# A change to a kernel

A Trainium2 kernel in Tile for eight cores. Each change is traced through the code before it is run; then its result is given, and at the end why.

## The reference

~~~python
import jax, jax.numpy as jnp
from jax import lax
import numpy as np
D_MODEL = 1024
BATCH = 1
SEQ = 1024
DEPTH = 1
CHUNK = 64
Q_BLOCK = 128
POOL_WIDTH = D_MODEL // 2
POOL_WINDOWS = (2, 4, 8, 16)
N_POOL_GROUPS = len(POOL_WINDOWS)
POOL_GROUP = POOL_WIDTH // N_POOL_GROUPS
SB_HEAD_DIM = 64
SB_HEADS = (D_MODEL // 2) // SB_HEAD_DIM
SB_WIDTH = SB_HEADS * SB_HEAD_DIM
IN_WIDTH = POOL_WIDTH + 3 * SB_WIDTH
N_BRANCHES = 2
D_FF = 4 * D_MODEL
RMS_EPS = 1e-6
kernel_name = "hybrid_pool_stickbreak_block"
def rmsnorm(x, gain):
    xf = x.astype(jnp.float32)
    y = xf * lax.rsqrt(jnp.mean(xf * xf, axis=-1, keepdims=True) + RMS_EPS)
    return (y * gain.astype(jnp.float32)).astype(x.dtype)
def multiscale_pool(u, w_pool_mix, pool_scale):
    S = u.shape[1]
    uf = u.astype(jnp.float32)
    cs = jnp.concatenate([jnp.zeros_like(uf[:, :1]), jnp.cumsum(uf, axis=1)], axis=1)
    hi = jnp.arange(S) + 1
    outs = []
    for g, w in enumerate(POOL_WINDOWS):
        c0, c1 = g * POOL_GROUP, (g + 1) * POOL_GROUP
        lo = jnp.maximum(hi - w, 0)
        csg = cs[:, :, c0:c1]
        win_sum = csg[:, hi] - csg[:, lo]
        count = (hi - lo).astype(jnp.float32)[None, :, None]
        pooled = win_sum / count - uf[:, :, c0:c1]
        outs.append(jnp.einsum('bsc,cd->bsd', pooled.astype(u.dtype), w_pool_mix[g]))
    y = jnp.concatenate(outs, axis=-1)
    return y * pool_scale
def stick_breaking_attention(q, k, v):
    S = q.shape[2]
    scale = SB_HEAD_DIM ** -0.5
    outs = []
    for blk in range(S // Q_BLOCK):
        t0, t1 = blk * Q_BLOCK, (blk + 1) * Q_BLOCK
        qb, kb, vb = q[:, :, t0:t1], k[:, :, :t1], v[:, :, :t1]
        z = jnp.einsum('bhqd,bhkd->bhqk', qb, kb).astype(jnp.float32) * scale
        mask = jnp.arange(t1)[None, :] < jnp.arange(t0, t1)[:, None]
        log_1mb = jnp.where(mask, jax.nn.log_sigmoid(-z), 0.0)
        tail = lax.cumsum(log_1mb, axis=3, reverse=True) - log_1mb
        attn = jnp.where(mask, jnp.exp(jax.nn.log_sigmoid(z) + tail), 0.0)
        outs.append(jnp.einsum('bhqk,bhkd->bhqd', attn.astype(vb.dtype), vb))
    return jnp.concatenate(outs, axis=2)
def setup_float32(seed: int = 0) -> dict:
    key = jax.random.key(0)
    ks = jax.random.split(key, 20)
    f32 = jnp.float32
    nrm = lambda k, shape, fan_in: jax.random.normal(k, shape, f32) * (fan_in ** -0.5)
    gain = lambda k, n: 1.0 + 0.02 * jax.random.normal(k, (n,), f32)
    return {
        "x": jax.random.normal(ks[0], (BATCH, SEQ, D_MODEL), f32),
        "g_pre_mix": gain(ks[1], D_MODEL),
        "w_in": nrm(ks[2], (D_MODEL, IN_WIDTH), D_MODEL),
        "w_pool_mix": nrm(ks[3], (N_POOL_GROUPS, POOL_GROUP, POOL_GROUP), POOL_GROUP),
        "pool_scale": gain(ks[4], POOL_WIDTH),
        "w_br_pool": nrm(ks[5], (POOL_WIDTH, D_MODEL), POOL_WIDTH),
        "w_br_sb": nrm(ks[6], (SB_WIDTH, D_MODEL), SB_WIDTH),
        "w_gate": nrm(ks[7], (D_MODEL, N_BRANCHES * D_MODEL), D_MODEL),
        "b_gate": 0.01 * jax.random.normal(ks[8], (N_BRANCHES * D_MODEL,), f32),
        "w_out": nrm(ks[9], (D_MODEL, D_MODEL), D_MODEL),
        "g_post_mix": gain(ks[10], D_MODEL),
        "g_pre_mlp": gain(ks[11], D_MODEL),
        "w_up": nrm(ks[12], (D_MODEL, D_FF), D_MODEL),
        "w_down": nrm(ks[13], (D_FF, D_MODEL), D_FF),
        "g_post_mlp": gain(ks[14], D_MODEL),
    }
def reference_float32(x, g_pre_mix, w_in, w_pool_mix, pool_scale, w_br_pool, w_br_sb,
              w_gate, b_gate, w_out, g_post_mix, g_pre_mlp, w_up, w_down, g_post_mlp):
    B, S, _ = x.shape
    for _layer in range(DEPTH):
        h = rmsnorm(x, g_pre_mix)
        proj = jnp.einsum('bsd,de->bse', h, w_in)
        u_pool = proj[..., :POOL_WIDTH]
        qkv = proj[..., POOL_WIDTH:].reshape(B, S, 3, SB_HEADS, SB_HEAD_DIM)
        q, k, v = (jnp.transpose(qkv[:, :, i], (0, 2, 1, 3)) for i in range(3))
        y_pool = jnp.einsum('bsc,cd->bsd', multiscale_pool(u_pool, w_pool_mix, pool_scale), w_br_pool)
        o_sb = stick_breaking_attention(q, k, v)
        o_sb = jnp.transpose(o_sb, (0, 2, 1, 3)).reshape(B, S, SB_WIDTH)
        y_sb = jnp.einsum('bsc,cd->bsd', o_sb, w_br_sb)
        gates = jax.nn.sigmoid(jnp.einsum('bsd,de->bse', h, w_gate) + b_gate)
        merged = gates[..., :D_MODEL] * y_pool + gates[..., D_MODEL:] * y_sb
        mix = jnp.einsum('bsd,de->bse', merged, w_out)
        x = x + rmsnorm(mix, g_post_mix)
        h2 = rmsnorm(x, g_pre_mlp)
        a = jnp.square(jax.nn.relu(jnp.einsum('bsd,df->bsf', h2, w_up)))
        ff = jnp.einsum('bsf,fd->bsd', a, w_down)
        x = x + rmsnorm(ff, g_post_mlp)
    return x
_drawn_inputs = setup_float32
def setup_float32(seed=0):
    import zlib
    import numpy as np
    out = dict(_drawn_inputs(seed))
    spreads = {}
    factors = {'g_pre_mix': 3.071,
     'pool_scale': 13.29,
     'b_gate': 23.428,
     'g_post_mix': 10.557,
     'g_pre_mlp': 37.414,
     'g_post_mlp': 60.537}
    for name, (base, spread) in spreads.items():
        noise = np.random.default_rng([zlib.crc32(name.encode()), seed]).standard_normal(out[name].shape)
        drawn = base * np.exp(spread * noise) if base else spread * noise
        out[name] = __import__('jax').numpy.asarray(drawn.astype(out[name].dtype))
    for name, factor in factors.items():
        out[name] = (out[name] * factor).astype(out[name].dtype)
    return out
def setup_inputs():
    return {k: jnp.asarray(v).astype(jnp.bfloat16) for k, v in setup_float32(0).items()}
def reference(**inputs):
    out = reference_float32(**{k: v.astype(jnp.float32) for k, v in inputs.items()})
    return jax.tree.map(lambda v: v.astype(jnp.bfloat16), out)
~~~

## The kernel

This version passes the check below.

~~~python
import functools
import ml_dtypes
import numpy as np
from concourse import bass, mybir
from concourse.libnrt import (
    TRN2_NUM_CORES_PER_NODE,
    PhysicalAddress,
    get_dma_mask_from_physical,
    logical_to_physical_core_id,
)
from concourse.kernels.custom_comms.operand import DstId, remote_transfer
BF = mybir.dt.bfloat16
FH = mybir.dt.float16
F32 = mybir.dt.float32
FR = mybir.dt.float32r
ACT = mybir.ActivationFunctionType
ALU = mybir.AluOpType
GROUPS = [list(range(8))]
NODE = TRN2_NUM_CORES_PER_NODE
EPS = 1e-6
WINDOWS = (2, 4, 8, 16)
def input_shard_spec():
    return {
        "w_up": (None, "hbm"),
        "w_down": ("hbm", None),
    }
@functools.cache
def _phys(node_id_4):
    return [logical_to_physical_core_id(lg, node_id_4, trn_type="TRN2") for lg in range(NODE)]
def _peers(arm):
    lg = arm.logical
    base = lg - lg % 8
    return _phys(arm.node_id_4)[base:base + 8], lg % 8
def _pick(mask, n, taken):
    es = [e for e in range(16) if (mask & ~taken) >> e & 1][:n]
    assert len(es) == n
    return sum(1 << e for e in es)
@functools.cache
def _spread(me, peers):
    masks = {p: get_dma_mask_from_physical(me, p) for p in peers}
    cross = 0xFFFF
    for m in masks.values():
        cross &= m
    out, taken = {}, 0
    for p in sorted(peers, key=lambda p: bin(masks[p]).count("1")):
        m = masks[p]
        if bin(m).count("1") == 16:
            m = m & ~cross
        out[p] = _pick(m, 2, taken)
        taken |= out[p]
    return out
@functools.cache
def _pair_plan(node_id_4):
    phys_of = [logical_to_physical_core_id(lg, node_id_4, trn_type="TRN2") for lg in range(NODE)]
    out = {}
    for lg, ps in enumerate(phys_of):
        pd = phys_of[lg ^ 1]
        out[ps] = (pd, get_dma_mask_from_physical(ps, pd))
    return out
def _bands():
    t = np.arange(128)
    d = t[None, :] - t[:, None]
    tab = np.zeros((8, 128, 3, 128), np.float32)
    for c in range(8):
        w = WINDOWS[c // 2]
        eye = (d == 0).astype(np.float32)
        near = ((d >= 0) & (d < w)).astype(np.float32)
        tab[c, :, 0] = near / w - eye
        tab[c, :, 1] = ((d + 128 < w) & (d + 128 >= 0)) / w
        tab[c, :, 2] = near / np.minimum(t + 1, w)[None, :] - eye
    return tab.astype(np.float16)
def kernel(tc, ins, outs):
    nc = tc.nc
    x2 = ins["x"][0]
    out = outs[0][0]
    eye = np.eye(128)
    ki, qi = np.arange(128)[:, None], np.arange(128)[None, :]
    c_id16 = nc.inline_tensor(eye.astype(np.float16), name="c_id16")
    cb = np.stack([eye, np.where(ki < qi, 0.0, -1e30)], 1).astype(ml_dtypes.bfloat16)
    c_b = nc.inline_tensor(np.ascontiguousarray(cb), name="c_b")
    tri = np.stack([-(ki >= qi).astype(np.float32), -np.ones((128, 128), np.float32), eye.astype(np.float32)], 1)
    c_tri = nc.inline_tensor(np.ascontiguousarray(tri), name="c_tri")
    c_band = nc.inline_tensor(_bands(), name="c_band")
    sp = nc.sync.partition_id()
    vp = nc.vector.partition_id()
    POOL = [mybir.EngineType.Pool]
    with (
        tc.sbuf_pool(name="const", bufs=1) as cp,
        tc.sbuf_pool(name="wts", bufs=1) as wp,
        tc.sbuf_pool(name="work", bufs=1) as wk,
        tc.sbuf_pool(name="rg", bufs=1) as rg,
        tc.tile_pool(name="psA", bufs=4, space=bass.MemoryType.PSUM) as psA,
        tc.tile_pool(name="psG", bufs=2, space=bass.MemoryType.PSUM) as psG,
        tc.tile_pool(name="psT", bufs=2, space=bass.MemoryType.PSUM) as psT,
    ):
        class Region:
            def __init__(self, base, size):
                self.base, self.size, self.at, self.tags = base, size, base, {}
            def tile(self, shape, dt, name, tag=None, bufs=1):
                n = int(np.prod(shape[1:])) * (2 if dt in (BF, FH) else 4)
                n = (n + 31) // 32 * 32
                if tag in self.tags:
                    off = self.tags[tag]
                else:
                    off = self.at
                    self.at += n * bufs
                    assert self.at <= self.base + self.size, (name, self.at - self.base, self.size)
                    if tag:
                        self.tags[tag] = off
                kw = dict(tag=tag) if tag else {}
                return rg.tile(list(shape), dt, name=name, offset=off, bufs=bufs, **kw)
            def again(self):
                return Region(self.base, self.size)
        KB = 1024
        early = Region(0, 48 * KB)
        attn = Region(48 * KB, 40 * KB - 256)
        gate = Region(88 * KB - 256, 32 * KB)
        def ps(dt=F32, shape=(128, 512)):
            return psA.tile(list(shape), dt, name="ps", tag="ps")
        def pg_(dt=F32, shape=(128, 512)):
            return psG.tile(list(shape), dt, name="pg", tag="pg")
        def psacc(dt=F32, shape=(128, 512)):
            return psT.tile(list(shape), dt, name="acc", tag="acc")
        cbt = cp.tile([128, 2, 128], BF, name="cbt")
        idb, mask = cbt[:, 0, :], cbt[:, 1, :]
        gpre = cp.tile([128, 8], BF, name="gpre")
        nc.scalar.dma_start(out=gpre[:], in_=ins["g_pre_mix"][:].rearrange("(k p) -> p k", p=128))
        id16 = cp.tile([128, 128], FH, name="id16")
        nc.scalar.dma_start(out=id16[:], in_=c_id16[:, :])
        nc.scalar.dma_start(out=cbt[:], in_=c_b[:, :, :])
        xb = []
        for j in range(4):
            t = early.tile([128, 1024], BF, name=f"xb{j}")
            nc.sync.dma_start(out=t[:], in_=x2[bass.ds((sp % 2) * 128 + 256 * j, 128), :])
            xb.append(t)
        wraw = early.tile([128, 8, 256], BF, name="wraw")
        for i in range(4):
            off = sp * 64 + (0 if i == 3 else 512 * (i + 1))
            nc.sync.dma_start(
                out=wraw[:, :, i * 64:(i + 1) * 64],
                in_=ins["w_in"][:, bass.ds(off, 64)].rearrange("(k p) c -> p k c", p=128),
            )
        trit = cp.tile([128, 3, 128], FR, name="trit")
        band = cp.tile([128, 3, 128], FH, name="band")
        bg = cp.tile([128, 16], BF, name="bg")
        psc = cp.tile([128, 4], BF, name="psc")
        gpl = cp.tile([128, 8], BF, name="gpl")
        qT = wk.tile([128, 1024], FH, name="qT")
        kT = wk.tile([128, 1024], FH, name="kT")
        order = mybir.DependencyInfo(mybir.DependencyClass.NoSync, mybir.DependencyReason.DATA)
        idle = cp.tile([128, 128], FH, name="idle")
        nc.gpsimd.memset(idle[:], 0.0)
        warm = psacc()
        def keep_warm(n, after=None):
            for _ in range(n):
                w_ = nc.tensor.matmul(warm[:, 0:128], lhsT=idle[:], rhs=idle[:], start=True, stop=True)
                if after is not None:
                    tc.add_manual_dep(w_.ins, after.ins.name, order, reason="between transposes")
        keep_warm(42)
        epsc = cp.tile([128, 2], F32, name="epsc")
        nc.gpsimd.memset(epsc[:, 0:1], EPS)
        nc.gpsimd.memset(epsc[:, 1:2], float(np.log(0.5)))
        def exchange(dst, body, total, sem=0):
            with tc.collective(replica_groups=GROUPS, shared_outs=[dst], sems=2) as cc:
                passed = cc.remote_sem_update_broadcast(cc.sems[1]).ins
                for arm in tc.SwitchCoreId(POOL, n=2 * NODE):
                    body(cc, arm)
                if total is not None:
                    cc.wait_inc(cc.sems[0], total, acquire=[dst])
                return cc.wait_inc(cc.sems[1], passed.remote_sem_inc(), acquire=[dst])
        def all_to_all(dst, src):
            def body(cc, arm):
                peers, me = _peers(arm)
                eng = _spread(int(arm) % NODE, tuple(peers))
                lo = 64 * (me % 2)
                cc.remote_dma_fused([
                    remote_transfer(dst_ids=[DstId(rid=arm.pa.rid, pnc=PhysicalAddress.from_phys(p).pnc)],
                                    dma_engine_mask=eng[p], remote_sem=cc.sems[0].sem,
                                    src=src[:, s, :], dst=dst[lo:lo + 64, me // 2, :])
                    for s, p in enumerate(peers)
                ])
            return exchange(dst[:], body, 16)
        def pair_send(dst, src):
            def body(cc, arm):
                pd, msk = _pair_plan(arm.node_id_4)[int(arm) % NODE]
                assert msk == 0xFFFF
                cc.remote_dma_fused([
                    remote_transfer(dst_ids=[DstId(rid=arm.pa.rid, pnc=PhysicalAddress.from_phys(pd).pnc)],
                                    dma_engine_mask=msk, remote_sem=cc.sems[0].sem, src=src, dst=dst)
                ])
            return exchange(dst, body, 16)
        gpre32 = cp.tile([128, 8], F32, name="gpre32")
        nc.gpsimd.tensor_copy(out=gpre32[:], in_=gpre[:])
        bg32 = cp.tile([128, 16], F32, name="bg32")
        psc32 = cp.tile([128, 4], F32, name="psc32")
        gpl32 = cp.tile([128, 8], F32, name="gpl32")
        nc.scalar.preload_act_table_set("natural_log_exp_and_others")
        nc.gpsimd.memset(qT[64:128, :], 0.0)
        nc.gpsimd.memset(kT[64:128, :], 0.0)
        wi = early.tile([128, 8, 256], FH, name="wi")
        hT = [early.tile([128, 2, 8, 128], FH, name=f"hT{j}") for j in range(4)]
        ssx = cp.tile([128, 5], F32, name="ssx")
        lnx = cp.tile([128, 5], F32, name="lnx")
        rsx = cp.tile([128, 5], F32, name="rsx")
        vu = wk.tile([128, 8, 128], FH, name="vu")
        op = wk.tile([128, 8, 128], FH, name="op")
        last = {}
        def chain(inst, eng):
            if eng in last:
                tc.add_manual_dep(inst.ins, last[eng].ins.name, order, reason="issue order")
            last[eng] = inst
            return inst
        def rstd(j, src):
            junk = early.tile([128, 1024], BF, name="junk", tag="junk", bufs=2)
            c = slice(j, j + 1)
            chain(nc.scalar.activation(out=junk[:], in_=src[:], func=ACT.Square, accum_out=ssx[:, c]), "a")
            chain(nc.scalar.activation(out=lnx[:, c], in_=ssx[:, c], func=ACT.Ln, scale=1.0 / 1024, bias=epsc[:, 0:1]), "a")
            return chain(nc.scalar.activation(out=rsx[:, c], in_=lnx[:, c], func=ACT.Exp, scale=-0.5), "a")
        def turn(j, src):
            xn = early.tile([128, 1024], FH, name=f"xn{j}")
            chain(nc.vector.tensor_scalar(out=xn[:], in0=src[:], scalar1=rsx[:, j:j + 1], scalar2=None, op0=ALU.mult), "v")
            pt = pg_(FH, (128, 8, 128))
            for k in range(8):
                t_ = nc.tensor.transpose(pt[:, k, :], xn[:, k * 128:(k + 1) * 128], id16[:])
            if j < 2:
                keep_warm(22, t_)
            return pt
        def evac(j, pt):
            chain(nc.vector.tensor_copy(out=hT[j][:, bass.ds(vp % 2, 1), :, :].rearrange("p o k c -> p (o k) c"), in_=pt[:]), "v")
        def wscale(lo, ks, eng):
            for k in ks:
                src, dst = wraw[:, k, lo:lo + 128], wi[:, k, lo:lo + 128]
                if eng == "a":
                    chain(nc.scalar.activation(out=dst, in_=src, func=ACT.Copy, scale=gpre32[:, k:k + 1]), "a")
                else:
                    chain(nc.vector.tensor_scalar(out=dst, in0=src, scalar1=gpre32[:, k:k + 1], scalar2=None, op0=ALU.mult), "v")
        def hold(dmas, gate_):
            for d in dmas:
                tc.add_manual_dep(d.ins, gate_.ins.name, mybir.DependencyInfo(mybir.DependencyClass.Sync, mybir.DependencyReason.DATA), reason="after the exchange")
        arrived = cp.tile([1, 4], FH, name="arrived")
        def project_qk(g):
            cs = slice(g * 256, (g + 1) * 256)
            pq = ps(F32, (128, 2, 128))
            for k in range(8):
                nc.tensor.matmul(pq[:], lhsT=wi[:, k, 0:128], rhs=hT[g][:, :, k, :], start=(k == 0), stop=(k == 7))
            nc.scalar.activation(out=qT[0:64, cs], in_=pq[0:64].rearrange("p a b -> p (a b)"), func=ACT.Copy, scale=0.125)
            nc.vector.tensor_copy(out=kT[0:64, cs], in_=pq[64:128].rearrange("p a b -> p (a b)"))
        def project_vu(g):
            pv = ps(F32, (128, 2, 128))
            for r in range(2):
                for k in range(8):
                    nc.tensor.matmul(pv[:, r, :], lhsT=hT[g][:, r, k, :], rhs=wi[:, k, 128:256], start=(k == 0), stop=(k == 7))
            nc.vector.tensor_copy(out=vu[:, 2 * g:2 * g + 2, :], in_=pv[:])
        with tc.collective(replica_groups=GROUPS, shared_outs=[t[:] for t in hT], sems=5) as cc:
            passed = cc.remote_sem_update_broadcast(cc.sems[4]).ins
            def swap(js):
                for arm in tc.SwitchCoreId(POOL, n=2 * NODE):
                    pd, msk = _pair_plan(arm.node_id_4)[int(arm) % NODE]
                    half = arm.logical % 2
                    for j in js:
                        cc.remote_dma_fused([
                            remote_transfer(dst_ids=[DstId(rid=arm.pa.rid, pnc=PhysicalAddress.from_phys(pd).pnc)],
                                            dma_engine_mask=msk, remote_sem=cc.sems[j].sem,
                                            src=hT[j][:, half, :, :], dst=hT[j][:, half, :, :])
                        ])
                for j in js:
                    mark = cc.wait_inc(cc.sems[j], 16, acquire=[hT[j][:]])
                return mark
            rstd(0, xb[0])
            rstd(1, xb[1])
            evac(0, turn(0, xb[0]))
            mark = swap((0,))
            gatekeeper = nc.gpsimd.memset(arrived[:, 2:3], 0.0)
            tc.add_manual_dep(gatekeeper.ins, mark.ins.name, order, reason="behind the sends")
            rstd(2, xb[2])
            rstd(3, xb[3])
            wscale(128, range(8), "a")
            pt = turn(1, xb[1])
            wscale(0, range(5), "v")
            evac(1, pt)
            wscale(0, range(5, 8), "v")
            project_qk(0)
            mark = swap((1,))
            xo = wk.tile([128, 1024], BF, name="xo")
            small = [
                nc.sync.dma_start(out=xo[:], in_=x2[bass.ds(sp * 128, 128), :]),
                nc.sync.dma_start(out=band[:], in_=c_band[bass.ds(sp, 1)].rearrange("o p a b -> p (o a) b")),
                nc.sync.dma_start(out=trit[:].bitcast(F32), in_=c_tri[:, :, :]),
            ]
            hold(small, gatekeeper)
            pt2, pt3 = turn(2, xb[2]), turn(3, xb[3])
            evac(2, pt2)
            evac(3, pt3)
            project_qk(1)
            project_vu(0)
            project_vu(1)
            mark = swap((2, 3))
            cc.wait_inc(cc.sems[4], passed.remote_sem_inc(), acquire=[t[:] for t in hT])
        gatekeeper = nc.gpsimd.memset(arrived[:, 3:4], 0.0)
        tc.add_manual_dep(gatekeeper.ins, mark.ins.name, order, reason="behind the sends")
        for g in (2, 3):
            project_qk(g)
            project_vu(g)
        e = rstd(4, xo)
        pt = turn(4, xo)
        hTo = wk.tile([128, 8, 128], FH, name="hTo")
        nc.vector.tensor_tensor(out=hTo[:], in0=pt[:], in1=gpre32[:].unsqueeze(2).to_broadcast([128, 8, 128]), op=ALU.mult)
        soft = nc.scalar.preload_act_table_set("softplus")
        tc.add_manual_dep(soft.ins, e.ins.name, order, reason="after the norms")
        def rows(tile, src, n, per):
            out_ = []
            for i in range(0, n, per):
                d = nc.sync.dma_start(
                    out=tile[:, i:i + per, :], in_=src[i * 128:(i + per) * 128, :].rearrange("(k p) c -> p k c", p=128)
                )
                out_.append(d)
            return out_
        early_held = [
            nc.sync.dma_start(out=bg[:], in_=ins["b_gate"][:].rearrange("(m p) -> p m", p=128)),
            nc.sync.dma_start(out=psc[:], in_=ins["pool_scale"][:].rearrange("(g p) -> p g", p=128)),
            nc.sync.dma_start(out=gpl[:], in_=ins["g_pre_mlp"][:].rearrange("(k p) -> p k", p=128)),
        ]
        wg = gate.tile([128, 8, 2048], BF, name="wg")
        for i in range(8):
            early_held.append(nc.sync.dma_start(
                out=wg[:, :, i * 256:(i + 1) * 256],
                in_=ins["w_gate"][:, i * 256:(i + 1) * 256].rearrange("(k p) c -> p k c", p=128),
            ))
        wmix = wp.tile([128, 4, 128], BF, name="wmix")
        early_held.append(nc.sync.dma_start(out=wmix[:], in_=ins["w_pool_mix"][:, :, :].rearrange("g p d -> p g d")))
        wbp = wp.tile([128, 4, 1024], BF, name="wbp")
        early_held += rows(wbp, ins["w_br_pool"], 4, 2)
        wbs = wp.tile([128, 4, 1024], BF, name="wbs")
        early_held += rows(wbs, ins["w_br_sb"], 4, 2)
        wo = wp.tile([128, 8, 1024], BF, name="wo")
        early_held += rows(wo, ins["w_out"], 8, 2)
        hold(early_held, gatekeeper)
        nc.gpsimd.tensor_copy(out=bg32[:], in_=bg[:])
        nc.gpsimd.tensor_copy(out=psc32[:], in_=psc[:])
        nc.gpsimd.tensor_copy(out=gpl32[:], in_=gpl[:])
        for h in range(2):
            pp = ps(F32, (128, 4, 128))
            for r in range(4):
                b = 4 * h + r
                nc.tensor.matmul(pp[:, r, :], lhsT=vu[:, b, :], rhs=band[:, 2 if b == 0 else 0, :], start=True, stop=(b == 0))
                if b:
                    nc.tensor.matmul(pp[:, r, :], lhsT=vu[:, b - 1, :], rhs=band[:, 1, :], start=False, stop=True)
            nc.vector.tensor_copy(out=op[64:128, 4 * h:4 * h + 4, :], in_=pp[64:128])
        poR = wk.tile([128, 4, 128], FH, name="poR")
        all_to_all(poR, op[64:128])
        def zmat(pz, j, q0, n, diag, last):
            nc.tensor.matmul(pz[:, 0:n], lhsT=kT[:, j * 128:(j + 1) * 128], rhs=qT[:, q0:q0 + n], start=True, stop=False if (diag or not last) else True, skip_group_check=True)
            if diag:
                nc.tensor.matmul(pz[:, 0:128], lhsT=idb, rhs=mask, start=False, stop=last, skip_group_check=True)
        blocks = []
        for h in range(2):
            for j in range(4 * h + 3, -1, -1):
                q0 = max(128 * j, 512 * h)
                blocks.append((h, j, q0, 512 * (h + 1) - q0, j >= 4 * h))
        L, S = {}, {}
        for h, j, q0, n, diag in blocks:
            pz = ps()
            zmat(pz, j, q0, n, diag, True)
            lp = attn.tile([128, n], FR, name=f"L{h}_{j}")
            a = nc.scalar.activation(out=lp[:], in_=pz[:, 0:n], func=ACT.Softplus)
            tc.add_manual_dep(a.ins, soft.ins.name, order, reason="table first")
            L[h, j] = lp
            if j > 0:
                fresh = 128 if diag else 0
                if n == fresh:
                    S[h, j] = lp
                    continue
                s = attn.tile([128, n], FR, name=f"S{h}_{j}")
                if fresh:
                    nc.vector.tensor_copy(out=s[:, 0:128], in_=lp[:, 0:128].bitcast(F32))
                prev = S[h, j + 1]
                nc.vector.tensor_tensor(out=s[:, fresh:n], in0=lp[:, fresh:n].bitcast(F32), in1=prev[:, :].bitcast(F32), op=ALU.add)
                S[h, j] = s
        for h in range(2):
            po = psacc()
            nj = 4 * h + 4
            for j in range(nj):
                q0 = max(128 * j, 512 * h)
                n = 512 * (h + 1) - q0
                diag = j >= 4 * h
                pz = ps()
                zmat(pz, j, q0, n, diag, False)
                lastblk = j == nj - 1
                nc.tensor.matmul(pz[:, 0:n], lhsT=trit[:, 0, :], rhs=L[h, j][:], start=False, stop=lastblk, skip_group_check=True)
                if not lastblk:
                    fresh = 128 if diag else 0
                    nc.tensor.matmul(pz[:, fresh:n], lhsT=trit[:, 1, :], rhs=S[h, j + 1][:], start=False, stop=True, skip_group_check=True)
                at = attn.tile([128, 512], FH, name="at", tag="at", bufs=4)
                nc.scalar.activation(out=at[:, 0:n], in_=pz[:, 0:n], func=ACT.Exp)
                c0 = q0 - 512 * h
                av = nc.tensor.matmul(po[:, c0:512], lhsT=vu[:, j, :], rhs=at[:, 0:n], start=(j == 0), stop=lastblk, skip_group_check=True)
            nc.vector.tensor_copy(out=op[0:64, 4 * h:4 * h + 4, :], in_=po[0:64, :].rearrange("p (a b) -> p a b", a=4))
        oR = wk.tile([128, 4, 128], FH, name="oR")
        mark = all_to_all(oR, op[0:64])
        tg = wk.tile([128, 16, 128], F32, name="tg")
        bgh = cp.tile([128, 16], F32, name="bgh")
        nc.vector.tensor_scalar(out=bgh[:], in0=bg32[:], scalar1=0.5, scalar2=None, op0=ALU.mult)
        def gates(c):
            pg = (ps if c == 1 else pg_)(F32, (128, 4, 128))
            for m in range(4):
                mm = c * 4 + m
                for k in range(8):
                    last_gate = nc.tensor.matmul(pg[:, m, :], lhsT=wg[:, k, mm * 128:(mm + 1) * 128], rhs=hTo[:, k, :], start=(k == 0), stop=(k == 7))
            for m in range(4):
                mm = c * 4 + m
                t = nc.scalar.activation(out=tg[:, mm, :], in_=pg[:, m, :], func=ACT.Tanh, scale=0.5, bias=bgh[:, mm:mm + 1])
            return t, last_gate
        mp = wk.tile([128, 8, 128], F32, name="mp")
        gates(0)
        pm = psacc(F32, (128, 4, 128))
        for g in range(4):
            mm_ = nc.tensor.matmul(pm[:, g, :], lhsT=wmix[:, g, :], rhs=poR[:, g, :], start=True, stop=True)
            tc.add_manual_dep(mm_.ins, av.ins.name, order, reason="after attention")
        ym = wk.tile([128, 4, 128], FH, name="ym")
        nc.vector.tensor_tensor(out=ym[:], in0=pm[:], in1=psc32[:].unsqueeze(2).to_broadcast([128, 4, 128]), op=ALU.mult)
        gates(1)
        for c in range(2):
            py = ps(F32, (128, 4, 128))
            for m in range(4):
                mm = c * 4 + m
                for g in range(4):
                    nc.tensor.matmul(py[:, m, :], lhsT=wbp[:, g, mm * 128:(mm + 1) * 128], rhs=ym[:, g, :], start=(g == 0), stop=(g == 3))
            sl = slice(c * 4, (c + 1) * 4)
            nc.vector.scalar_tensor_tensor(out=mp[:, sl, :], in0=tg[:, sl, :], scalar=1.0, in1=py[:], op0=ALU.add, op1=ALU.mult)
        for c in range(2, 4):
            tanh, last_gate = gates(c)
        table = nc.scalar.preload_act_table_set("natural_log_exp_and_others")
        tc.add_manual_dep(table.ins, tanh.ins.name, order, reason="after the last tanh")
        early2 = early.again()
        gate2 = gate.again()
        attn2 = attn.again()
        gatekeeper = nc.gpsimd.memset(arrived[:, 0:1], 0.0)
        tc.add_manual_dep(gatekeeper.ins, mark.ins.name, order, reason="behind the sends")
        held = []
        gpm = cp.tile([128, 1024], BF, name="gpm")
        held.append(nc.sync.dma_start(out=gpm[:], in_=ins["g_post_mix"][:].partition_broadcast(128)))
        gpo = cp.tile([128, 1024], BF, name="gpo")
        held.append(nc.sync.dma_start(out=gpo[:], in_=ins["g_post_mlp"][:].partition_broadcast(128)))
        wu = early2.tile([128, 8, 2048], BF, name="wu")
        wd = attn2.tile([128, 16, 1024], BF, name="wd")
        for i in range(8):
            held.append(nc.sync.dma_start(
                out=wu[:, :, i * 256:(i + 1) * 256],
                in_=ins["w_up"][:, i * 256:(i + 1) * 256].rearrange("(k p) c -> p k c", p=128),
            ))
        held += rows(wd, ins["w_down"], 6, 1)
        hold(held, gatekeeper)
        def wd_rest():
            return [nc.sync.dma_start(out=wd[:, i, :], in_=ins["w_down"][i * 128:(i + 1) * 128, :]) for i in range(6, 16)]
        mT = wk.tile([128, 8, 128], FH, name="mT")
        ms = early2.tile([128, 8, 128], F32, name="ms")
        for c in range(2):
            py = ps(F32, (128, 4, 128))
            for m in range(4):
                mm = c * 4 + m
                for g in range(4):
                    mm_ = nc.tensor.matmul(py[:, m, :], lhsT=wbs[:, g, mm * 128:(mm + 1) * 128], rhs=oR[:, g, :], start=(g == 0), stop=(g == 3))
                    tc.add_manual_dep(mm_.ins, last_gate.ins.name, order, reason="after the gates")
            sl = slice(c * 4, (c + 1) * 4)
            nc.vector.scalar_tensor_tensor(out=ms[:, sl, :], in0=tg[:, 8 + c * 4:8 + (c + 1) * 4, :], scalar=1.0, in1=py[:], op0=ALU.add, op1=ALU.mult)
            nc.vector.tensor_tensor(out=mT[:, sl, :], in0=ms[:, sl, :], in1=mp[:, sl, :], op=ALU.add)
        pmx = [psacc(), psacc()]
        for half in range(2):
          for n in range(2):
            for m in range(4 * half, 4 * half + 4):
                nc.tensor.matmul(pmx[n][:], lhsT=mT[:, m, :], rhs=wo[:, m, n * 512:(n + 1) * 512], start=(m == 0), stop=(m == 7))
        stat = cp.tile([128, 16], F32, name="stat")
        def sq(i, p):
            jk = gate2.tile([128, 512], F32, name="jk", tag="jk", bufs=2)
            a = nc.scalar.activation(out=jk[:], in_=p, func=ACT.Square, accum_out=stat[:, i:i + 1])
            tc.add_manual_dep(a.ins, table.ins.name, order, reason="table first")
        tm = gate2.tile([128, 1024], FH, name="tm")
        x1 = gate2.tile([128, 1024], F32, name="x1")
        h2T = gate2.tile([128, 8, 128], BF, name="h2T")
        dgs = gate2.tile([128, 128], FH, name="dgs")
        for n in range(2):
            sl = slice(n * 512, (n + 1) * 512)
            sq(n, pmx[n][:])
            nc.vector.tensor_tensor(out=tm[:, sl], in0=pmx[n][:], in1=gpm[:, sl], op=ALU.mult)
            if n == 0:
                nc.vector.tensor_scalar(out=stat[:, 2:3], in0=stat[:, 0:1], scalar1=0.25 / 1024, scalar2=EPS, op0=ALU.mult, op1=ALU.add)
        hps = [pg_(F32, (128, 4, 128)) for n in range(2)]
        for k in range(8):
            nc.tensor.matmul(hps[k // 4][:, k % 4, :], lhsT=xo[:, k * 128:(k + 1) * 128], rhs=idb, start=(k % 4 == 0), stop=False, skip_group_check=True)
        nc.scalar.activation(out=stat[:, 3:4], in_=stat[:, 1:2], func=ACT.Ln, scale=0.25 / 1024, bias=stat[:, 2:3])
        nc.scalar.activation(out=stat[:, 4:5], in_=stat[:, 3:4], func=ACT.Exp, scale=-0.5, bias=epsc[:, 1:2])
        nc.vector.tensor_scalar(out=dgs[:], in0=id16[:], scalar1=stat[:, 4:5], scalar2=None, op0=ALU.mult)
        for k in range(8):
            nc.tensor.matmul(hps[k // 4][:, k % 4, :], lhsT=tm[:, k * 128:(k + 1) * 128], rhs=dgs[:], start=False, stop=(k % 4 == 3), skip_group_check=True)
        for k in range(4):
            nc.scalar.activation(out=h2T[:, k, :], in_=hps[0][:, k, :], func=ACT.Copy, scale=gpl32[:, k:k + 1])
        turned = nc.vector.tensor_tensor(out=h2T[:, 4:8, :], in0=hps[1][:], in1=gpl32[:, 4:8].unsqueeze(2).to_broadcast([128, 4, 128]), op=ALU.mult)
        h2P = gate2.tile([128, 8, 128], BF, name="h2P")
        mark = pair_send(h2P[:], h2T[:])
        gatekeeper = nc.gpsimd.memset(arrived[:, 1:2], 0.0)
        tc.add_manual_dep(gatekeeper.ins, mark.ins.name, order, reason="behind the sends")
        hold(wd_rest(), gatekeeper)
        for n in range(2):
            sl = slice(n * 512, (n + 1) * 512)
            xs = nc.vector.scalar_tensor_tensor(out=x1[:, sl], in0=tm[:, sl], scalar=stat[:, 4:5], in1=xo[:, sl], op0=ALU.mult, op1=ALU.add)
            tc.add_manual_dep(xs.ins, turned.ins.name, order, reason="later")
            sq(5 + n, x1[:, sl])
        nc.vector.tensor_tensor(out=stat[:, 7:8], in0=stat[:, 5:6], in1=stat[:, 6:7], op=ALU.add)
        nc.scalar.activation(out=stat[:, 8:9], in_=stat[:, 7:8], func=ACT.Ln, scale=1.0 / 1024, bias=epsc[:, 0:1])
        nc.scalar.activation(out=stat[:, 9:10], in_=stat[:, 8:9], func=ACT.Exp, scale=-2.0)
        nc.vector.tensor_scalar(out=stat[:, 9:10], in0=stat[:, 9:10], scalar1=1.0 / 1024, scalar2=None, op0=ALU.mult)
        nc.vector.tensor_scalar(out=stat[:, 10:11], in0=stat[:, 8:9], scalar1=-1.0, scalar2=None, op0=ALU.mult)
        aT = gate2.tile([128, 2, 16, 128], BF, name="aT")
        for w, src in ((0, h2T), (1, h2P)):
            for c in range(4):
                pa_ = ps(F32, (128, 4, 128))
                for m in range(4):
                    mm = c * 4 + m
                    for k in range(8):
                        nc.tensor.matmul(pa_[:, m, :], lhsT=wu[:, k, mm * 128:(mm + 1) * 128], rhs=src[:, k, :], start=(k == 0), stop=(k == 7))
                ar = early2.tile([128, 4, 128], F32, name="ar", tag="ar", bufs=2)
                nc.scalar.activation(out=ar[:], in_=pa_[:], func=ACT.Relu)
                nc.vector.tensor_tensor(out=aT[:, w, c * 4:(c + 1) * 4, :], in0=ar[:], in1=ar[:], op=ALU.mult)
        snd = early2.tile([128, 1024], FR, name="snd")
        rcv = attn2.tile([128, 1024], FR, name="rcv")
        halves = [wk.tile([128, 8, 256], BF, name=f"part{n}") for n in range(4)]
        t2 = gate2.tile([128, 1024], F32, name="t2")
        for w in (1, 0):
            for n in range(2):
                sl = slice(n * 512, (n + 1) * 512)
                p = psacc()
                for m in range(16):
                    nc.tensor.matmul(p[:], lhsT=aT[:, w, m, :], rhs=wd[:, m, sl], start=(m == 0), stop=(m == 15 and w == 1))
                if w == 1:
                    nc.vector.tensor_copy(out=snd[:, sl], in_=p[:])
                else:
                    nc.tensor.matmul(p[:], lhsT=trit[:, 2, :], rhs=rcv[:, sl], start=False, stop=True)
                    sq(11 + n, p[:])
                    nc.vector.tensor_tensor(out=t2[:, sl], in0=p[:], in1=gpo[:, sl], op=ALU.mult)
                    if n == 0:
                        nc.vector.tensor_scalar(out=stat[:, 13:14], in0=stat[:, 11:12], scalar1=stat[:, 9:10], scalar2=EPS, op0=ALU.mult, op1=ALU.add)
            if w == 1:
                pair_send(rcv[:], snd[:])
        nc.scalar.activation(out=stat[:, 14:15], in_=stat[:, 12:13], func=ACT.Ln, scale=stat[:, 9:10], bias=stat[:, 13:14])
        nc.scalar.activation(out=stat[:, 15:16], in_=stat[:, 14:15], func=ACT.Exp, scale=-0.5, bias=stat[:, 10:11])
        res = wk.tile([128, 1024], BF, name="res")
        for n in range(4):
            sl = slice(n * 256, (n + 1) * 256)
            nc.vector.scalar_tensor_tensor(out=res[:, sl], in0=t2[:, sl], scalar=stat[:, 15:16], in1=x1[:, sl], op0=ALU.mult, op1=ALU.add)
        view = out.rearrange("(r p) f -> p r f", p=128)
        with tc.collective(replica_groups=GROUPS, shared_outs=[h[:] for h in halves], sems=5) as cc:
            passed = cc.remote_sem_update_broadcast(cc.sems[4]).ins
            for arm in tc.SwitchCoreId(POOL + [mybir.EngineType.SP], n=2 * NODE):
                peers, me = _peers(arm)
                if me:
                    for n in range(4):
                        cc.remote_dma_fused([
                            remote_transfer(dst_ids=[DstId(rid=arm.pa.rid, pnc=PhysicalAddress.from_phys(peers[0]).pnc)],
                                            dma_engine_mask=get_dma_mask_from_physical(peers[me], peers[0]), remote_sem=cc.sems[n].sem,
                                            src=res[:, n * 256:(n + 1) * 256], dst=halves[n][:, me, :])
                        ])
                else:
                    nc.sync.dma_start(out=out[0:128, :], in_=res[:])
                    got = sum(bin(get_dma_mask_from_physical(p, peers[0])).count("1") for p in peers[1:])
                    for n in range(4):
                        cc.wait_inc(cc.sems[n], got, acquire=[halves[n][:]])
                        nc.sync.dma_start(out=view[:, 1:8, n * 256:(n + 1) * 256], in_=halves[n][:, 1:8, :])
            cc.wait_inc(cc.sems[4], passed.remote_sem_inc(), acquire=[h[:] for h in halves])
~~~

## The check

Each version is built for the chip and then run in the instruction-level simulator with its race detector on. The run must end, and the outputs must be finite and agree with the reference within bounds. A version can fail by a data race, a semaphore race, a deadlock, NaN or inf, wrong values, a read of memory that it has not written, or a refusal by the build. The simulator fills memory that was never written with NaN and refuses most reads of bytes that still belong to an earlier tile. Tile gives a tile its slot at its first write; tiles of one tag take their slots in the order in which the code first writes them, while other ready work may be reordered; a deadlock over slots is found when the kernel is built.

## Change 1, to the kernel above

~~~diff
--- before.py
+++ after.py
@@ -76,7 +76,7 @@
     eye = np.eye(128)
     ki, qi = np.arange(128)[:, None], np.arange(128)[None, :]
     c_id16 = nc.inline_tensor(eye.astype(np.float16), name="c_id16")
-    cb = np.stack([eye, np.where(ki < qi, 0.0, -1e30)], 1).astype(ml_dtypes.bfloat16)
+    cb = np.stack([eye, np.where(ki < qi, 3e38, 0.0)], 1).astype(ml_dtypes.bfloat16)
     c_b = nc.inline_tensor(np.ascontiguousarray(cb), name="c_b")
     tri = np.stack([-(ki >= qi).astype(np.float32), -np.ones((128, 128), np.float32), eye.astype(np.float32)], 1)
     c_tri = nc.inline_tensor(np.ascontiguousarray(tri), name="c_tri")
@@ -307,9 +307,9 @@
         nc.vector.tensor_tensor(out=hTo[:], in0=pt[:], in1=gpre32[:].unsqueeze(2).to_broadcast([128, 8, 128]), op=ALU.mult)
         soft = nc.scalar.preload_act_table_set("softplus")
         tc.add_manual_dep(soft.ins, e.ins.name, order, reason="after the norms")
-        def rows(tile, src, n, per):
+        def rows(tile, src, lo, hi, per):
             out_ = []
-            for i in range(0, n, per):
+            for i in range(lo, hi, per):
                 d = nc.sync.dma_start(
                     out=tile[:, i:i + per, :], in_=src[i * 128:(i + per) * 128, :].rearrange("(k p) c -> p k c", p=128)
                 )
@@ -329,11 +329,11 @@
         wmix = wp.tile([128, 4, 128], BF, name="wmix")
         early_held.append(nc.sync.dma_start(out=wmix[:], in_=ins["w_pool_mix"][:, :, :].rearrange("g p d -> p g d")))
         wbp = wp.tile([128, 4, 1024], BF, name="wbp")
-        early_held += rows(wbp, ins["w_br_pool"], 4, 2)
+        early_held += rows(wbp, ins["w_br_pool"], 0, 4, 2)
         wbs = wp.tile([128, 4, 1024], BF, name="wbs")
-        early_held += rows(wbs, ins["w_br_sb"], 4, 2)
+        early_held += rows(wbs, ins["w_br_sb"], 0, 4, 2)
         wo = wp.tile([128, 8, 1024], BF, name="wo")
-        early_held += rows(wo, ins["w_out"], 8, 2)
+        early_held += rows(wo, ins["w_out"], 0, 4, 2)
         hold(early_held, gatekeeper)
         nc.gpsimd.tensor_copy(out=bg32[:], in_=bg[:])
         nc.gpsimd.tensor_copy(out=psc32[:], in_=psc[:])
@@ -348,52 +348,71 @@
             nc.vector.tensor_copy(out=op[64:128, 4 * h:4 * h + 4, :], in_=pp[64:128])
         poR = wk.tile([128, 4, 128], FH, name="poR")
         all_to_all(poR, op[64:128])
-        def zmat(pz, j, q0, n, diag, last):
-            nc.tensor.matmul(pz[:, 0:n], lhsT=kT[:, j * 128:(j + 1) * 128], rhs=qT[:, q0:q0 + n], start=True, stop=False if (diag or not last) else True, skip_group_check=True)
-            if diag:
-                nc.tensor.matmul(pz[:, 0:128], lhsT=idb, rhs=mask, start=False, stop=last, skip_group_check=True)
-        blocks = []
+        def zmat(pz, j, q0, n, first):
+            nc.tensor.matmul(pz, lhsT=kT[:, j * 128:(j + 1) * 128], rhs=qT[:, q0:q0 + n], start=first, stop=True, skip_group_check=True)
+        def span(h, j):
+            q0 = max(128 * j, 512 * h)
+            return q0, 512 * (h + 1) - q0, j >= 4 * h
+        def cut(t):
+            nc.vector.tensor_tensor(out=t[:, 0:128], in0=t[:, 0:128].bitcast(F32) if t.dtype == FR else t[:, 0:128], in1=mask, op=ALU.min)
+        L, S, Z = {}, {}, {}
+        pair = psacc()
         for h in range(2):
             for j in range(4 * h + 3, -1, -1):
-                q0 = max(128 * j, 512 * h)
-                blocks.append((h, j, q0, 512 * (h + 1) - q0, j >= 4 * h))
-        L, S = {}, {}
-        for h, j, q0, n, diag in blocks:
-            pz = ps()
-            zmat(pz, j, q0, n, diag, True)
-            lp = attn.tile([128, n], FR, name=f"L{h}_{j}")
-            a = nc.scalar.activation(out=lp[:], in_=pz[:, 0:n], func=ACT.Softplus)
-            tc.add_manual_dep(a.ins, soft.ins.name, order, reason="table first")
-            L[h, j] = lp
-            if j > 0:
+                q0, n, diag = span(h, j)
+                if h == 0 and j % 2:
+                    pz, first = pair[:, (0 if j == 3 else 128):][:, 0:n], j == 3
+                else:
+                    pz, first = ps()[:, 0:n], True
+                zmat(pz, j, q0, n, first)
+                if (h == 0 and j % 2) or (h == 1 and j < 4):
+                    Z[h, j] = pz
+                lp = attn.tile([128, n], FR, name=f"L{h}_{j}")
+                a = nc.scalar.activation(out=lp[:], in_=pz, func=ACT.Softplus)
+                tc.add_manual_dep(a.ins, soft.ins.name, order, reason="table first")
+                if diag:
+                    cut(lp)
+                L[h, j] = lp
+                if j > 0:
+                    fresh = 128 if diag else 0
+                    if n == fresh:
+                        S[h, j] = lp
+                        continue
+                    s = attn.tile([128, n], FR, name=f"S{h}_{j}")
+                    if fresh:
+                        nc.vector.tensor_copy(out=s[:, 0:128], in_=lp[:, 0:128].bitcast(F32))
+                    prev = S[h, j + 1]
+                    nc.vector.tensor_tensor(out=s[:, fresh:n], in0=lp[:, fresh:n].bitcast(F32), in1=prev[:, :].bitcast(F32), op=ALU.add)
+                    S[h, j] = s
+        def weights(h, j):
+            q0, n, diag = span(h, j)
+            pz = Z.get((h, j))
+            if pz is None:
+                pz = ps()[:, 0:n]
+                zmat(pz, j, q0, n, True)
+            nc.tensor.matmul(pz, lhsT=trit[:, 0, :], rhs=L[h, j][:], start=False, stop=True, skip_group_check=True)
+            if j < 4 * h + 3:
                 fresh = 128 if diag else 0
-                if n == fresh:
-                    S[h, j] = lp
-                    continue
-                s = attn.tile([128, n], FR, name=f"S{h}_{j}")
-                if fresh:
-                    nc.vector.tensor_copy(out=s[:, 0:128], in_=lp[:, 0:128].bitcast(F32))
-                prev = S[h, j + 1]
-                nc.vector.tensor_tensor(out=s[:, fresh:n], in0=lp[:, fresh:n].bitcast(F32), in1=prev[:, :].bitcast(F32), op=ALU.add)
-                S[h, j] = s
-        for h in range(2):
-            po = psacc()
-            nj = 4 * h + 4
-            for j in range(nj):
-                q0 = max(128 * j, 512 * h)
-                n = 512 * (h + 1) - q0
-                diag = j >= 4 * h
-                pz = ps()
-                zmat(pz, j, q0, n, diag, False)
-                lastblk = j == nj - 1
-                nc.tensor.matmul(pz[:, 0:n], lhsT=trit[:, 0, :], rhs=L[h, j][:], start=False, stop=lastblk, skip_group_check=True)
-                if not lastblk:
-                    fresh = 128 if diag else 0
-                    nc.tensor.matmul(pz[:, fresh:n], lhsT=trit[:, 1, :], rhs=S[h, j + 1][:], start=False, stop=True, skip_group_check=True)
-                at = attn.tile([128, 512], FH, name="at", tag="at", bufs=4)
-                nc.scalar.activation(out=at[:, 0:n], in_=pz[:, 0:n], func=ACT.Exp)
-                c0 = q0 - 512 * h
-                av = nc.tensor.matmul(po[:, c0:512], lhsT=vu[:, j, :], rhs=at[:, 0:n], start=(j == 0), stop=lastblk, skip_group_check=True)
+                nc.tensor.matmul(pz[:, fresh:n], lhsT=trit[:, 1, :], rhs=S[h, j + 1][:], start=False, stop=True, skip_group_check=True)
+            at = attn.tile([128, 512], FH, name="at", tag="at", bufs=5)
+            nc.scalar.activation(out=at[:, 0:n], in_=pz, func=ACT.Exp)
+            if diag:
+                cut(at)
+            return at
+        def values(h, j, at, po):
+            q0, n, diag = span(h, j)
+            return nc.tensor.matmul(po[:, q0 - 512 * h:512], lhsT=vu[:, j, :], rhs=at[:, 0:n], start=(j == 0), stop=(j == 4 * h + 3), skip_group_check=True)
+        po = psacc()
+        for h, js in ((1, range(8)), (0, (3, 1, 0, 2))):
+            ats = {}
+            for j in js:
+                ats[j] = weights(h, j)
+                if h == 1:
+                    values(h, j, ats[j], po)
+            if h == 0:
+                po = psacc()
+                for j in range(4):
+                    av = values(h, j, ats[j], po)
             nc.vector.tensor_copy(out=op[0:64, 4 * h:4 * h + 4, :], in_=po[0:64, :].rearrange("p (a b) -> p a b", a=4))
         oR = wk.tile([128, 4, 128], FH, name="oR")
         mark = all_to_all(oR, op[0:64])
@@ -436,11 +455,10 @@
         attn2 = attn.again()
         gatekeeper = nc.gpsimd.memset(arrived[:, 0:1], 0.0)
         tc.add_manual_dep(gatekeeper.ins, mark.ins.name, order, reason="behind the sends")
-        held = []
+        held = rows(wo, ins["w_out"], 4, 8, 2)
         gpm = cp.tile([128, 1024], BF, name="gpm")
         held.append(nc.sync.dma_start(out=gpm[:], in_=ins["g_post_mix"][:].partition_broadcast(128)))
         gpo = cp.tile([128, 1024], BF, name="gpo")
-        held.append(nc.sync.dma_start(out=gpo[:], in_=ins["g_post_mlp"][:].partition_broadcast(128)))
         wu = early2.tile([128, 8, 2048], BF, name="wu")
         wd = attn2.tile([128, 16, 1024], BF, name="wd")
         for i in range(8):
@@ -448,10 +466,10 @@
                 out=wu[:, :, i * 256:(i + 1) * 256],
                 in_=ins["w_up"][:, i * 256:(i + 1) * 256].rearrange("(k p) c -> p k c", p=128),
             ))
-        held += rows(wd, ins["w_down"], 6, 1)
+        held += rows(wd, ins["w_down"], 0, 4, 1)
         hold(held, gatekeeper)
         def wd_rest():
-            return [nc.sync.dma_start(out=wd[:, i, :], in_=ins["w_down"][i * 128:(i + 1) * 128, :]) for i in range(6, 16)]
+            return rows(wd, ins["w_down"], 4, 16, 1) + [nc.sync.dma_start(out=gpo[:], in_=ins["g_post_mlp"][:].partition_broadcast(128))]
         mT = wk.tile([128, 8, 128], FH, name="mT")
         ms = early2.tile([128, 8, 128], F32, name="ms")
         for c in range(2):
~~~

### Trace

1. Hunks in order.
 - `cb`: the second plane becomes 3e38 where `ki < qi`, else 0; it is used as `mask` from `cbt`.
 - `rows` takes `lo, hi`. Calls for `wbp` and `wbs` keep 0..4; `wo` loads 0..4 early.
 - Attention: the `blocks` list goes. New are `zmat` with `first`, `span`, `cut`, `Z`, a `pair` tile of tag `acc`, `weights`, `values`, and `at` with bufs=5. Half 1 now runs before half 0.
 - `held` starts with `wo` 4..8, loses `gpo`, and takes `wd` 0..4.
 - `wd_rest` loads `wd` 4..16 and `gpo`.

2. Mask algebra. `mask[k, q]` is 3e38 where key < query. Is 3e38 finite in bf16? The bf16 range is that of fp32, so it is. `cut(lp)` takes min(softplus, mask): kept entries are unchanged, and masked ones become 0 because softplus is not negative. The reference's `log_1mb` is 0 there. The fresh columns of `S` are copied from `lp` after `cut` in trace order, and for j=3 or 7 `S[h, j] = lp` is the same tile, already cut. The sums agree with the reference.

3. `cut` operands. For L, out is FR, in0 is the F32 bitcast and in1 is bf16; for `at`, FH with bf16. All are SBUF and start at partition 0, so the quadrants are equal and no hang pair arises. In0 and out coincide element for element. The Trainium skill's VectorE page gives `tensor_tensor` no 2-port mode, so the split-half hazard of in-place work does not apply. Output L keeps dtype FR for the following matmul. Each `cut` follows its ACT write and precedes PE reads; these are tile dependencies, which get semaphores.

4. Masked weights. In `weights` no mask enters the exponent. For a masked row m >= q, the `trit[:, 0]` term sums L[k, q] for k >= m, all zero, and diagonal columns get no S term from a later block. The exponent is therefore z itself. How large? `g_pre_mix` is scaled by 3.071, so q and k have a spread near 3.07, and a 64-term dot times 0.125 has a spread near 9.4. Values above 11.1 occur among the masked entries, and exp exceeds 65504, the fp16 limit. `at` is FH, so those entries become inf, or a saturated value, on the way. `cut(at)` then takes min(inf, 0) = 0, with no multiplication and hence no NaN. Kept entries have exponent <= 0 apart from rounding and are unaffected by min with 3e38. Columns 128 on of a diagonal block are all key < query, so they are bounded too. The values matmul sees only finite data. What remains is whether the check objects to an inf in an intermediate that is overwritten before any matmul; the printed check asks for finite outputs. This stays open as the main risk.

5. `pair`, half 0. j=3: q0=384, n=128, `pair[:, 0:128]`, start=True. j=2: own `ps`. j=1: q0=128, n=384, `pair[:, 128:][:, 0:384]`, columns 128..511, start=False. By the PSUM page, start=True clears the whole bank's bits and sets only columns 0..127. So j=1 finds clear bits and overwrites. Could j=1 be issued before j=3? j=3 needs `kT` block 3 and `qT` 384..511; j=1 needs `qT` 128..511, which includes that same projection, and it is traced later. Nothing makes it ready sooner. Softplus of j=3 against the j=1 matmul is one bank with two engines, which Tile's bank tracking serializes.

6. Second use of stored scores. `weights(0, 3)` adds with start=False onto columns 0..127, whose bits are set. `weights(0, 1)` adds `trit` 0 over 128..511; then `fresh=128` adds `S[0, 2]` (256 columns) onto pz[128:384], 256 columns. No start=True lands in that bank in between: `po` for half 1 is another `acc` tile and so another bank. The ACT read leaves the bits alone. For half 1, j=3..0, each `ps` has its own start=True and n=512, and the additions are full width; `S[1, j+1]` is 512 wide for j+1 = 1..4. Shapes match.

7. Slots of tag `ps`, four. First pass: (0,2), (0,0), (1,7), (1,6), (1,5), (1,4) are released by their softplus. Then (1,3), (1,2), (1,1), (1,0) are held, filling all four. `weights(1, 0)` needs no new tile, nor do 1, 2, 3; each exp frees one. `weights(1, 4)` then asks for a slot, freed by the exp of (1,0). 5, 6 and 7 follow, then (0,0) and (0,2). No request precedes the release it needs. The earlier `pp` tiles are evacuated independently.

8. Slots of tag `acc`, two. `warm` ends with its last matmul. Then `pair`, the first `po`, the second `po`. The second `po` is first written by `values(0, 0)`, after `weights` for 3, 1, 0, 2, all issued without it; `pair` ends at the exp of (0,1), and the first `po` at its copy into `op`. Neither needs the second `po`. Later `pm` and `pmx` come after both.

9. `at`, bufs=5. Half 1 consumes each at once. Half 0 holds four before `values(0, 0)`; five slots suffice. `values` j=0 writes columns 0..511 with start=True in both halves, and later j add to suffixes: j=3 to 384..511, j=7 likewise. `op` blocks 4..7, then 0..3, both precede `all_to_all(oR, ...)`, and `av` is bound by the last loop.

10. Space in `attn`, limit 40704 bytes. L: 1280 + 3328 = 4608 columns, 18432 bytes. S: 640 + 2688 = 3328 columns, 13312 bytes. `at`: 5 x 1024 = 5120. Total 36864. It fits.

11. Weights. `wo` 0,2 go early and 4,6 in `held`; all eight blocks are written before the `pmx` matmuls. `wd`: 0..3, then 4..15, sixteen in all, both before the `p` matmuls in trace order. `rows(..., 1)` writes a one-block slice. `gpo` is written in `wd_rest`, called before the `t2` operation that reads it. `gpm` stays. The new DMAs hang on the same gatekeepers, already traced, so no cycle forms.

12. Table order. The exps carry no edge to `soft`, but each needs L, whose softplus has one. The first exp, (1,0), needs the whole half 1 chain.

13. Weighing. No race, slot cycle, unwritten read or wrong sum was found. The riskiest new access is the start=False score of j=1 in `pair`, closed by `first` being true at j=3, which clears the bank's bits. The remaining doubt is the fp16 overflow of masked `at` entries, cleaned by `cut(at)` before use. The forecast is a pass, with inf on the way as the alternative.

Verdict before the run: it passes the check (chance of passing: 70 in 100).

### Result

The version produced NaN or inf.

~~~text
concourse.bass_interp.WorkerFailure: Worker process crashed during simulation: 1 (exit code 1), 2 (exit code 1), 3 (exit code 1), 4 (exit code 1), 5 (exit code 1), 6 (exit code 1), 7 (exit code 1), 8 (exit code 1)
Worker 1 raised bass_rust.NonfiniteError: at_1921 has 1001 nonfinite elements, 6.109619140625%
(The other workers' errors are in this exception's `raised`, and on stderr.)
~~~

## Trying a fix

Step 4 found it: 1001 is 6.1096% of 16384, one 128 by 128 piece of the fp16 `at`, and masked scores exceed 11.1 there. `cut(at)` comes too late. The exponent can be bounded before `exp`; `cut(pz)` does so and leaves kept entries and fp16 weights alone.

~~~diff
--- before.py
+++ after.py
@@ -395,4 +395,6 @@
                 fresh = 128 if diag else 0
                 nc.tensor.matmul(pz[:, fresh:n], lhsT=trit[:, 1, :], rhs=S[h, j + 1][:], start=False, stop=True, skip_group_check=True)
+            if diag:
+                cut(pz)
             at = attn.tile([128, 512], FH, name="at", tag="at", bufs=5)
             nc.scalar.activation(out=at[:, 0:n], in_=pz, func=ACT.Exp)
~~~

`min` with the mask leaves a kept exponent as it is and brings a masked one to at most 0, so `exp` stays at or below 1 there and `cut(at)` still makes it 0. The new operation reads one fp32 PSUM operand and writes it back in 4-byte words; no later matmul adds to those columns. No slot or space is added. The remaining risk is a fault in the reordered halves or weight loads that the inf hid. Chance of passing: 86 in 100.

The patched version passed the check.

The run confirms that bounding the exponent before `exp` removes the nonfinite `at` and that no further fault shows; the patched version was not run on a chip. The patch cures the fault. It keeps the late mask: on the eight diagonal blocks `exp` now waits for a VectorE `min`, and `cut(at)` still follows it. An fp32 tile for `exp`, with `cut` writing the fp16 `at` on those blocks, would be another place to mend (not run).

## Why change 1 failed

The rule that decides is the check's: a version fails by NaN or inf, and the message applies it to an intermediate tile, which `cut` reads as in0 here, even though `cut` would remove the inf. Before the change, the mask matmul in `zmat` added -1e30 to the masked scores, so the same `exp` gave 0 there.

On a chip only the checker would object, by the code: `cut(at)` takes the min with 0 before any matmul reads the entries (not run).

The trace in hindsight. Step 4 went wrong in its closing, and step 13 carried it on. Step 4 derived the overflow, then leaned on "the printed check asks for finite outputs". The check also says that a version fails by NaN or inf, and nothing printed limits that to outputs. With the exponents of step 4, three printed facts were enough to forecast a failure: `at` is `FH`, Exp precedes `cut(at)`, and `cut` itself reads the inf as in0.

Step 5 asks which of the two `pair` matmuls is ready sooner, which is not a rule. Its last sentence holds the rule: the softplus of j=3 waits for the j=3 matmul, and Tile makes the j=1 matmul wait for that softplus, since two engines touch one bank of one tile. The byte and slot counts of steps 7 to 10 recount correctly.

To carry over. When a mask moves from before an exponential to after it, compare the largest exponent that the masked entries now reach with the output dtype's limit (about 11.09 for fp16), and count an inf in the intermediate tile as a failure if the next instruction reads it, even if that instruction removes it.
